# A change to a kernel

A Trainium2 kernel in Tile. Each change is traced through the code before it is run; then its result is given, and at the end why.

## The inputs

From the reference program:

~~~python
D_MODEL = 1024
BATCH = 1
SEQ = 1024
DEPTH = 1
MEM_LEN = 256
SSM_WIDTH = D_MODEL // 2
SSM_GROUP = 16
SSM_GROUPS = SSM_WIDTH // SSM_GROUP
SSM_STATE = 64
SSM_LOG_STEP_MIN = math.log(1e-3)
SSM_LOG_STEP_MAX = math.log(1e-1)
GLA_WIDTH = D_MODEL - SSM_WIDTH
GLA_HEADS = 4
GLA_DV = GLA_WIDTH // GLA_HEADS
GLA_DK = GLA_DV // 2
GLA_KEY_WIDTH = GLA_HEADS * GLA_DK
GLA_GATE_RANK = 16
GLA_TAU = 16.0
GLA_CHUNK = 16
MIX_WIDTH = SSM_WIDTH + GLA_WIDTH
IN_COLS = SSM_WIDTH + 2 * GLA_KEY_WIDTH + 2 * GLA_WIDTH + GLA_GATE_RANK
MEM_HEADS = 4
MEM_HEAD_DIM = D_MODEL // MEM_HEADS
D_FF = 4 * D_MODEL
DN_ALPHA = (2.0 * DEPTH) ** 0.25
DN_BETA = (8.0 * DEPTH) ** -0.25
LN_EPS = 1e-5
kernel_name = "hybrid_s5_gla_memxattn_deepnorm"
~~~

The reference program's inputs, by name, type and shape:

~~~text
x: float32 [1, 1024, 1024]
mem: float32 [1, 256, 1024]
emb_ln_g: float32 [1024]
emb_ln_b: float32 [1024]
mem_ln_g: float32 [1024]
mem_ln_b: float32 [1024]
w_in: float32 [1, 1024, 2064]
ssm_lam_re: float32 [1, 32, 64]
ssm_lam_im: float32 [1, 32, 64]
ssm_log_step: float32 [1, 32]
ssm_b_re: float32 [1, 32, 64, 16]
ssm_b_im: float32 [1, 32, 64, 16]
ssm_c_re: float32 [1, 32, 16, 64]
ssm_c_im: float32 [1, 32, 16, 64]
ssm_d: float32 [1, 32, 16]
w_glu: float32 [1, 512, 512]
b_glu: float32 [1, 512]
w_gate_up: float32 [1, 16, 256]
b_gate: float32 [1, 256]
gla_norm_g: float32 [1, 512]
w_out: float32 [1, 1024, 1024]
ln1_g: float32 [1, 1024]
ln1_b: float32 [1, 1024]
w_mq: float32 [1, 1024, 1024]
w_mkv: float32 [1, 1024, 2048]
w_mo: float32 [1, 1024, 1024]
ln2_g: float32 [1, 1024]
ln2_b: float32 [1, 1024]
w_ff1: float32 [1, 1024, 4096]
w_ff2: float32 [1, 4096, 1024]
ln3_g: float32 [1, 1024]
ln3_b: float32 [1, 1024]
~~~

## The kernel

This version passes the check below. Parts that the changes do not touch are left out, as marked.

~~~python
from contextlib import ExitStack
import concourse.bass as bass
import concourse.tile as tile
from concourse import mybir
from concourse._compat import with_exitstack
F32 = mybir.dt.float32
F32R = mybir.dt.float32r
I32 = mybir.dt.int32
U8 = mybir.dt.uint8
AF = mybir.ActivationFunctionType
ALU = mybir.AluOpType
AX = mybir.AxisListType
PSUM = bass.MemoryType.PSUM
DRAM = bass.MemoryType.DRAM
P = 128
D = 1024
SEQ = 1024
NT = SEQ // P
MEM = 256
NG = 32
NJ = NG // 2
SH = 16
T = 8
EPS = 1e-5
ALPHA = 2.0 ** 0.25
TAU = 16.0
LEVELS = (1, 2, 4, 8, 16, 32, 64)
MAGIC = 12582912.0
FP = 30
FA = 5
FB = 5
FT = 4
LIGHT = True
GA = 8
GB = 2.3
GC = 5
@with_exitstack
def hybrid_layer(
    ctx: ExitStack,
    tc: tile.TileContext,
    x, mem, emb_ln_g, emb_ln_b, mem_ln_g, mem_ln_b, w_in,
    ssm_lam_re, ssm_lam_im, ssm_log_step, ssm_b_re, ssm_b_im, ssm_c_re, ssm_c_im, ssm_d,
    w_glu, b_glu, w_gate_up, b_gate, gla_norm_g, w_out, ln1_g, ln1_b,
    w_mq, w_mkv, w_mo, ln2_g, ln2_b, w_ff1, w_ff2, ln3_g, ln3_b,
    out,
):
    nc = tc.nc
    V = nc.vector
    A = nc.scalar
    G = nc.gpsimd
    PE = nc.tensor
    x, mem, out = x[0], mem[0], out[0]
    w_in, w_glu, w_gate_up, w_out = w_in[0], w_glu[0], w_gate_up[0], w_out[0]
    w_mq, w_mkv, w_mo, w_ff1, w_ff2 = w_mq[0], w_mkv[0], w_mo[0], w_ff1[0], w_ff2[0]
    dram = ctx.enter_context(tc.tile_pool(name="dram", bufs=1, space=DRAM))
    h0_d = dram.tile([SEQ, D], F32, name="h0_d")
    u_d = dram.tile([512, T, P], F32, name="u_d")
    y_d = dram.tile([512, T, P], F32, name="y_d")
    gk_d = dram.tile([P, 2, SEQ], F32, name="gk_d")
    v_d = dram.tile([SEQ, 512], F32, name="v_d")
    sr_d = dram.tile([SEQ, 512], F32, name="sr_d")
    a_d = dram.tile([D, D], F32, name="a_d")
    vw_d = dram.tile([D, D], F32, name="vw_d")
    taps_d = dram.tile([NJ // 2, SH, 2, 2, 2 * P], F32, name="taps_d")
    const = ctx.enter_context(tc.tile_pool(name="const", bufs=1))
    small = ctx.enter_context(tc.tile_pool(name="small", bufs=4))
    rowp = ctx.enter_context(tc.tile_pool(name="rowp", bufs=1))
    rawp = ctx.enter_context(tc.tile_pool(name="rawp", bufs=4))
    wp = ctx.enter_context(tc.tile_pool(name="wp", bufs=5))
    arena = ctx.enter_context(tc.tile_pool(name="arena", bufs=9))
    stage = ctx.enter_context(tc.tile_pool(name="stage", bufs=2))
    psp = ctx.enter_context(tc.tile_pool(name="psp", bufs=2, space=PSUM))
    def slot(name, shape, dtype=F32):
        return arena.tile(shape, dtype, tag="s", name=name)
    def bank(tag="d", shape=(P, 512)):
        return psp.tile(list(shape), F32, tag=tag, bufs={"d": 3, "s": 3, "g": 2}[tag], name="ps_" + tag)
    def ts(e, o, i, s1, s2=None, op0=ALU.mult, op1=None):
        if s2 is None:
            e.tensor_scalar(out=o, in0=i, scalar1=s1, scalar2=None, op0=op0)
        else:
            e.tensor_scalar(out=o, in0=i, scalar1=s1, scalar2=s2, op0=op0, op1=op1)
    def tt(e, o, a, b, op):
        e.tensor_tensor(out=o, in0=a, in1=b, op=op)
    def stt(e, o, a, s, b, op0, op1):
        e.scalar_tensor_tensor(out=o, in0=a, scalar=s, in1=b, op0=op0, op1=op1)
    def act(o, i, f=AF.Copy, **kw):
        A.activation(out=o, in_=i, func=f, **kw)
    def split(hi, lo, src, scale=None, e=nc.vector):
        if scale is None:
            act(hi, src)
            tt(e, lo, src, hi.bitcast(F32), ALU.subtract)
        else:
            act(hi, src, scale=scale)
            stt(V, lo, src, scale, hi.bitcast(F32), ALU.mult, ALU.subtract)
    P3 = ((0, 0), (0, 1), (1, 0))
    def mm3(o, lhs, rhs, first, last):
        for n, (i, j) in enumerate(P3):
            PE.matmul(o, lhs(i), rhs(j), start=first and n == 0, stop=last and n == 2)
    def rsqrt(e, y, v, t):
        ts(e, y.bitcast(I32), v.bitcast(I32), -0.5, 1597463007.0, ALU.mult, ALU.add)
        for _ in range(3):
            stt(e, t, y, -0.5, y, ALU.mult, ALU.mult)
            tt(e, t, t, v, ALU.mult)
            stt(e, y, t, 1.5, y, ALU.add, ALU.mult)
    def rsqrt1(y, v, eps, t):
        vh, w = t[:, 0:1], t[:, 1:2]
        ts(V, vh, v, eps, -0.5, ALU.add, ALU.mult)
        ts(V, y.bitcast(I32), vh.bitcast(I32), -0.5, 1597463007.0 - 2.0 ** 30 - 2.0 ** 22, ALU.mult, ALU.add)
        for _ in range(3):
            stt(V, w, y, vh, y, ALU.mult, ALU.mult)
            stt(V, y, w, 1.5, y, ALU.add, ALU.mult)
    ident = const.tile([P, P], F32, name="ident")
    G.memset(ident, 0.0)
    G.affine_select(out=ident, in_=ident, compare_op=ALU.not_equal, fill=1.0, base=0,
                    pattern=[[-1, P]], channel_multiplier=1)
    def weight(src, shape, e=nc.vector):
        raw = rawp.tile(shape, F32, tag="raw", name="raw")
        nc.sync.dma_start(out=raw, in_=src)
        hl = wp.tile([P, 2] + list(shape[1:]), F32R, tag="w", name="hl")
        split(hl[:, 0], hl[:, 1], raw, e=e)
        return hl
    def wcols(src, k0, c0, e=nc.vector):
        return weight(src[k0 * P:(k0 + 2) * P, c0:c0 + 512].rearrange("(k p) n -> p k n", p=P), [P, 2, 512], e)
    def ln_rows(g, b):
        r = rowp.tile([P, 2, D], F32, tag="row", name="row")
        for i, v in enumerate((g, b)):
            if len(v.shape) == 1:
                v = v.rearrange("(o n) -> o n", o=1)
            nc.sync.dma_start(out=r[:, i, :], in_=v.to_broadcast([P, D]))
        return r
    def layer_norm(xt, rows, light=False):
        st = small.tile([P, 2, 6], F32, tag="st", name="st")
        mv = small.tile([P, 2], F32, tag="mv", name="mv")
        tq = small.tile([P, 4], F32, tag="tq", name="tq")
        for i in range(2):
            V.bn_stats(out=st[:, i, :], in_=xt[:, i * 512:(i + 1) * 512])
        V.bn_aggr(out=mv, in_=st)
        rsqrt1(tq[:, 0:1], mv[:, 1:2], EPS, tq[:, 1:3])
        lo_, hi_ = slice(0, 512), slice(512, D)
        if light:
            stt(V, xt[:, lo_], xt[:, lo_], mv[:, 0:1], rows[:, 0, lo_], ALU.subtract, ALU.mult)
            stt(V, tq[:, 3:4], mv[:, 0:1], -1.0, tq[:, 0:1], ALU.mult, ALU.mult)
            act(xt[:, hi_], xt[:, hi_], AF.Identity, scale=tq[:, 0:1], bias=tq[:, 3:4])
            tt(G, xt[:, hi_], xt[:, hi_], rows[:, 0, hi_], ALU.mult)
        else:
            stt(V, xt, xt, mv[:, 0:1], rows[:, 0, :], ALU.subtract, ALU.mult)
            act(xt[:, hi_], xt[:, hi_], scale=tq[:, 0:1])
        stt(V, xt[:, lo_], xt[:, lo_], tq[:, 0:1], rows[:, 1, lo_], ALU.mult, ALU.add)
        tt(G, xt[:, hi_], xt[:, hi_], rows[:, 1, hi_], ALU.add)
    def transposes(src_ap, dst):
        for b in range(2):
            pt = bank("s", (P, 4, P))
            for j in range(4):
                PE.transpose(pt[:, j, :], src_ap(4 * b + j), ident)
            hi, lo = dst(b)
            split(hi, lo, pt)
    mrow = slot("mrow", [P, 4, D])
    mnT = slot("mnT", [P, 2, 8, MEM], F32R)
    prm_s = slot("prm", [P, 4096])
    onerow = const.tile([1, P], F32, name="onerow")
    G.memset(onerow, 1.0)
    vecs = [prm_s[0:1, 0:D]]
    def spread(dst, src):
        for n in range(2):
            ps = bank("d")
            PE.matmul(ps, onerow, src[:, n * 512:(n + 1) * 512], start=True, stop=True)
            act(dst[:, n * 512:(n + 1) * 512], ps)
    for mt in range(2):
        nc.sync.dma_start(out=mrow[:, 2 + mt, :], in_=mem[mt * P:(mt + 1) * P, :])
        if mt == 0:
            nc.sync.dma_start(out=vecs[0], in_=mem_ln_b.rearrange("(o n) -> o n", o=1))
            nc.sync.dma_start(out=mrow[:, 0, :], in_=mem_ln_g.rearrange("(o n) -> o n", o=1).to_broadcast([P, D]))
    spread(mrow[:, 1, :], vecs[0])
    for mt in range(2):
        xm = mrow[:, 2 + mt, :]
        layer_norm(xm, mrow)
        transposes(lambda k: xm[:, k * P:(k + 1) * P],
                   lambda b: tuple(mnT[:, hl, 4 * b:4 * b + 4, mt * P:(mt + 1) * P] for hl in range(2)))
    def h0(k, hl):
        return h0T[k // 4][hl][:, k % 4, :]
    class Filler:
        def __init__(self, *streams):
            self.streams = list(streams)
        def __iter__(self):
            for z in self.streams:
                yield from z
        def run(self, us=1e9):
            while us > 0 and self.streams:
                c = next(self.streams[0], None)
                if c is None:
                    self.streams.pop(0)
                else:
                    us -= c
    def alternate(*streams):
        streams = [(iter(z), n) for z, n in streams]
        while streams:
            for z in list(streams):
                for _ in range(z[1]):
                    c = next(z[0], None)
                    if c is None:
                        streams.remove(z)
                        break
                    yield c
    def mem_w(c0):
        return [weight(w_mkv[kk * 512:(kk + 1) * 512, c0:c0 + 256].rearrange("(k p) n -> p k n", p=P), [P, 4, 256], G)
                for kk in range(2)]
    def mem_proj(ws):
        ps = bank("d", (P, 2, MEM))
        for dk in range(2):
            for k in range(8):
                mm3(ps[:, dk, :], lambda i: ws[k // 4][:, i, k % 4, dk * P:(dk + 1) * P],
                    lambda j: mnT[:, j, k, :], k == 0, k == 7)
            yield 2.6
        o = stage.tile([P, 2, 2, MEM], F32R, tag="kv", bufs=1, name="kvT")
        split(o[:, 0], o[:, 1], ps)
        return o
    def mem_load(h):
        ws = mem_w(h * 256)
        raws = []
        for ch in range(2):
            raw = rawp.tile([P, 4, 256], F32, tag="raw", name="wq")
            nc.sync.dma_start(out=raw, in_=w_mq[ch * 512:(ch + 1) * 512, h * 256:(h + 1) * 256]
                              .rearrange("(k p) n -> p k n", p=P))
            raws.append(raw)
        return ws, raws
    def mem_wqT(raw, tag):
        wq = wp.tile([P, 2, 2, 512], F32R, tag="w", name="wqT")
        for dk in range(2):
            ps = bank(tag, (P, 4, P))
            for ck in range(4):
                PE.transpose(ps[:, ck, :], raw[:, ck, dk * P:(dk + 1) * P], ident)
            split(wq[:, 0, dk, :], wq[:, 1, dk, :], ps.rearrange("p a c -> p (a c)"))
        return wq
    def mem_stream(heads, tag):
        nxt = mem_load(heads[0])
        yield 0
        for h in heads:
# ... lines 238 to 244 left out
            for r0 in range(0, D, 256):
                ps = bank("d", (P, 2, MEM))
                for c in range(2):
                    ck = r0 // P + c
                    for dk in range(2):
                        mm3(ps[:, c, :], lambda i: wq[ck // 4][:, i, dk, ck % 4 * P:(ck % 4 + 1) * P],
                            lambda j: kT[:, j, dk, :], dk == 0, dk == 1)
                st = stage.tile([P, 2, MEM], F32, tag="rt", bufs=3, name="ast")
                act(st, ps)
                nc.scalar.dma_start(out=a_d[r0:r0 + 256, h * 256:(h + 1) * 256].rearrange("(c p) m -> p c m", p=P),
                                  in_=st)
                yield 1.3
            wo = [weight(w_mo[h * 256:(h + 1) * 256, n * 512:(n + 1) * 512].rearrange("(k p) n -> p k n", p=P),
                         [P, 2, 512], G) for n in range(2)]
            vT = yield from mem_proj(ws)
# ... lines 260 to 262 left out
            for n in range(2):
                for mt in range(2):
                    ps = bank()
                    for dk in range(2):
                        mm3(ps, lambda i: vT[:, i, dk, mt * P:(mt + 1) * P], lambda j: wo[n][:, j, dk, :],
                            dk == 0, dk == 1)
                    st = stage.tile([P, 512], F32, tag="rt", bufs=3, name="vst")
                    act(st, ps)
                    r0 = h * 256 + mt * P
                    nc.scalar.dma_start(out=vw_d[r0:r0 + P, n * 512:(n + 1) * 512], in_=st)
                    yield 1.3
    def z_block(w, tok, t, epi):
        po = bank()
        for k in range(8):
            mm3(po, lambda i: tok(h0(k, i), t), lambda j: w[k // 2][:, j, k % 2, :], k == 0, k == 7)
        epi(t, po)
    def z_tm(w, tok, epi):
        for t in range(NT):
            z_block(w, tok, t, epi)
    def tok_block(ap, t):
        return ap[:, t * P:(t + 1) * P]
    def tok_stride(ap, t):
        return ap.rearrange("p (c t) -> p t c", t=T)[:, t, :]
    def load_x(th):
        for i in range(4):
            tk = th * 4 + i
            nc.sync.dma_start(out=xs[th][:, i, :], in_=x[tk * P:(tk + 1) * P, :])
    fill = Filler(mem_stream([0], "g"))
    fill.run(6)
    xs = [slot("xs0", [P, 4, D])]
    load_x(0)
    fill.run(0.5)
    rows = ln_rows(emb_ln_g, emb_ln_b)
    fill.run(3.5)
    h0T = [[slot(f"h0T{kh}{hl}", [P, 4, SEQ], F32R) for hl in range(2)] for kh in range(2)]
    fill.run()
    xs.append(slot("xs1", [P, 4, D]))
    load_x(1)
    wr = [wcols(w_in, 2 * kp, 1536, G if kp % 2 else V) for kp in range(4)]
    ng = prm_s[:, 2944:3456]
    nc.sync.dma_start(out=ng, in_=gla_norm_g.to_broadcast([P, 512]))
    ts(G, ng, ng, 0.5)
    srs = []
    def r_epi(t, po):
        th_ = stage.tile([P, 512], F32, tag="rt", bufs=3, name="rt")
        act(th_, po, AF.Tanh, scale=0.5)
        if srs:
            srs.pop()()
        stt(V, th_, th_, 1.0, po, ALU.add, ALU.mult)
        tt(G if t < NT - 2 else V, th_, th_, ng, ALU.mult)
        srs.append(lambda: nc.scalar.dma_start(out=sr_d[t * P:(t + 1) * P, :], in_=th_))
    def embed(tk):
        xt = xs[tk // 4][:, tk % 4, :]
        layer_norm(xt, rows, LIGHT)
        transposes(lambda k: xt[:, k * P:(k + 1) * P],
                   lambda b: tuple(h0T[b][hl][:, :, tk * P:(tk + 1) * P] for hl in range(2)))
        nc.scalar.dma_start(out=h0_d[tk * P:(tk + 1) * P, :], in_=xt)
    for tk in range(3):
        embed(tk)
        if tk:
            z_block(wr, tok_block, tk - 1, r_epi)
    mask = const.tile([P, 5, 64], U8, name="mask")
    mk = prm_s[:, 1792:1792 + 5 * P].rearrange("p (a t) -> p a t", a=5)
    ii, jj, xf, gt, ge = (mk[:, i, :] for i in range(5))
    ii, jj = ii.bitcast(I32), jj.bitcast(I32)
    G.iota(ii, pattern=[[1, P]], base=0, channel_multiplier=0)
    G.iota(jj, pattern=[[0, P]], base=0, channel_multiplier=1)
    tt(V, gt, ii, jj, ALU.is_gt)
    tt(V, ii, ii, jj, ALU.bitwise_xor)
    tt(V, xf, ii, gt, ALU.mult)
    def right(ap, s, two):
        return ap.rearrange("p (n w s) -> p n w s", w=2, s=s)[:, :, two, :]
    for li, s in enumerate(LEVELS[:5]):
        ts(V, ge, xf, float(s), op0=ALU.is_ge)
        stt(V, mask[:, li, :].rearrange("p (n s) -> p n s", s=s), right(xf, s, 1), float(2 * s),
            right(ge, s, 1), ALU.is_lt, ALU.mult)
    scr = prm_s[:, 0:1024].rearrange("p (a j) -> p a j", j=NJ)
    scr_n = [0]
    def pt(n=1):
        i = scr_n[0]
        scr_n[0] += n
        return scr[:, i, :] if n == 1 else scr[:, i:i + n, :]
    e = V
    pm = stage.tile([P, P], F32, tag="cn", name="pm")
    lst = const.tile([P, 2], F32, name="lst")
    G.memset(pm, 0.0)
    nc.sync.dma_start(out=pm[0:16, :], in_=ssm_lam_re[0].rearrange("(j g) p -> j (g p)", g=2))
    nc.sync.dma_start(out=pm[32:48, :], in_=ssm_lam_im[0].rearrange("(j g) p -> j (g p)", g=2))
    nc.sync.dma_start(out=lst[64:80, :], in_=ssm_log_step[0].rearrange("(j g) -> j g", g=2))
    G.tensor_copy(out=pm[64:80, :].rearrange("j (g p) -> j g p", g=2),
                  in_=lst[64:80, :].unsqueeze(2).to_broadcast([16, 2, 64]))
    pps = bank("g")
    PE.transpose(pps[:, 0:P], pm, ident)
    prm = pt(6)
    V.tensor_copy(prm.rearrange("p a j -> p (a j)"), pps[:, 0:96])
    lr, li, ls = prm[:, 0, :], prm[:, 2, :], prm[:, 4, :]
    cps = bank("g", (P, 4, P))
    for ri, c in enumerate((ssm_c_re, ssm_c_im)):
        for jh in range(2):
            cn = stage.tile([P, P], F32, tag="cn", name="cn")
            for g in range(2):
                nc.sync.dma_start(out=cn[:, g * 64:(g + 1) * 64],
                                  in_=c[0].rearrange("(j g) h p -> g j h p", g=2)[g, jh * 8:(jh + 1) * 8])
            PE.transpose(cps[:, ri * 2 + jh, :], cn, ident)
    cst = prm_s[:, 2432:2944]
    V.tensor_copy(cst, cps.rearrange("p a b -> p (a b)"))
    for tk in range(3, NT):
        embed(tk)
        z_block(wr, tok_block, tk - 1, r_epi)
    wup = [prm_s[0:32, z:z + P] for z in (2304, 3968)]
    for a in range(2):
        for r in range(2):
            nc.sync.dma_start(out=wup[a][16 * r:16 * r + 16, :], in_=w_gate_up[:, a * P:(a + 1) * P])
    bgate = const.tile([P, 2], F32, name="bgate")
    nc.sync.dma_start(out=bgate, in_=b_gate.rearrange("o (t p) -> p (o t)", p=P))
    wg_raw = stage.tile([P, 8, 16], F32, tag="cn", name="wg_raw")
    nc.sync.dma_start(out=wg_raw, in_=w_in[:, 2048:2064].rearrange("(k p) n -> p k n", p=P))
    wg = wp.tile([P, 8, 32], F32R, tag="w", name="wg")
    split(wg[:, :, 0:16], wg[:, :, 16:32], wg_raw)
    glr = [prm_s[0:32, z:z + 512] for z in (1792, 3456)]
    for th in range(2):
        po = bank()
        for k in range(8):
            for j in range(2):
                PE.matmul(po[0:32, :], wg[:, k, :], h0(k, j)[:, th * 512:(th + 1) * 512],
                          start=k == 0 and j == 0, stop=k == 7 and j == 1)
        act(glr[th], po[0:32])
    z_block(wr, tok_block, NT - 1, r_epi)
    srs.pop()()
    def gate(th, a):
        po = bank("s")
        PE.matmul(po, wup[a], glr[th], start=True, stop=True)
        t1, t2 = (stage.tile([P, 512], F32, tag="rt", bufs=3, name="gst") for _ in range(2))
        act(t1, po, AF.Abs, bias=bgate[:, a:a + 1])
        act(t1, t1, AF.Exp, scale=-1.0)
        act(t1, t1, AF.Ln, bias=1.0)
        ts(V, t2, po, bgate[:, a:a + 1], 0.0, ALU.add, ALU.min)
        tt(V, t2, t2, t1, ALU.subtract)
        nc.sync.dma_start(out=gk_d[:, a, th * 512:(th + 1) * 512], in_=t2)
    gates = [(th, a) for th in range(2) for a in range(2)]
    par = rowp.tile([P, 2176], F32, tag="row", name="par")
    par_n = [0]
    def keep(*dims):
        n = 1
        for d in dims:
            n *= d
        o = par_n[0]
        par_n[0] += n
        names = "abcd"[:len(dims)]
        return par[:, o:o + n].rearrange("p (" + " ".join(names) + ") -> p " + " ".join(names),
                                         **dict(zip(names, dims)))
    C2 = keep(2, NJ, SH)
    V.tensor_copy(C2.rearrange("p r j h -> p (r j h)"), cst)
    Dt, e2 = keep(NJ), keep(SH)
    for gl in range(2):
        pr_ = slice(64 * gl, 64 * gl + SH)
        nc.sync.dma_start(out=Dt[pr_], in_=ssm_d[0].rearrange("(j g) h -> g h j", g=2)[gl])
        G.tensor_copy(out=e2[pr_], in_=ident[pr_, pr_])
    LOG2E, LN2H, LN2L = 1.4426950408889634, 0.693359375, -2.12194440e-4
    etmp = [pt() for _ in range(6)]
    def exp_parts(z):
        zc, n, r, em, sc, kk = etmp
        ex, ex1 = pt(), pt()
        ts(e, zc, z, 88.0, -90.0, ALU.min, ALU.max)
        ts(e, n, zc, LOG2E, MAGIC, ALU.mult, ALU.add)
        ts(e, n, n, MAGIC, op0=ALU.subtract)
        stt(e, r, n, -LN2H, zc, ALU.mult, ALU.add)
        stt(e, r, n, -LN2L, r, ALU.mult, ALU.add)
        ts(e, em, r, 1.0 / 5040)
        for c in (1.0 / 720, 1.0 / 120, 1.0 / 24, 1.0 / 6, 0.5, 1.0):
            stt(e, em, em, c, r, ALU.add, ALU.mult)
        ts(e, kk, n, 127.0, 0.0, ALU.add, ALU.max)
        ts(e, sc.bitcast(I32), kk, 8388608.0)
        stt(e, ex, em, 1.0, sc, ALU.add, ALU.mult)
        tt(e, em, em, sc, ALU.mult)
        stt(e, ex1, sc, -1.0, em, ALU.add, ALU.add)
        return ex, ex1
    def cmul(e, o_re, o_im, a_re, a_im, b_re, b_im, t):
        tt(e, o_re, a_re, b_re, ALU.mult)
        tt(e, t, a_im, b_im, ALU.mult)
        tt(e, o_re, o_re, t, ALU.subtract)
        tt(e, o_im, a_re, b_im, ALU.mult)
        tt(e, t, a_im, b_re, ALU.mult)
        tt(e, o_im, o_im, t, ALU.add)
    step, _ = exp_parts(ls)
    zre, zim = pt(), pt()
    tt(e, zre, lr, step, ALU.mult)
    tt(e, zim, li, step, ALU.mult)
    mag, mag1 = exp_parts(zre)
    kk, hh, x2, sn, cm1, cs = (pt() for _ in range(6))
    ts(e, kk, zim, 0.15915494309189535, MAGIC, ALU.mult, ALU.add)
    ts(e, kk, kk, MAGIC, op0=ALU.subtract)
    src = zim
    for c in (6.28125, 0.0019350051879882812, 3.0199159819e-07):
        stt(e, hh, kk, -c, src, ALU.mult, ALU.add)
        src = hh
    ts(e, hh, hh, 0.5)
    tt(e, x2, hh, hh, ALU.mult)
    f = [1.0]
    for i in range(1, 18):
        f.append(f[-1] * i)
    ts(e, sn, x2, -1.0 / f[15])
    for i, sg in ((13, 1), (11, -1), (9, 1), (7, -1), (5, 1), (3, -1)):
        stt(e, sn, sn, sg / f[i], x2, ALU.add, ALU.mult)
    stt(e, sn, sn, 1.0, hh, ALU.add, ALU.mult)
    ts(e, cs, x2, 1.0 / f[16])
    for i, sg in ((14, -1), (12, 1), (10, -1), (8, 1), (6, -1), (4, 1), (2, -1)):
        stt(e, cs, cs, sg / f[i], x2, ALU.add, ALU.mult)
    ts(e, cs, cs, 1.0, op0=ALU.add)
    stt(e, cm1, sn, -2.0, sn, ALU.mult, ALU.mult)
    stt(e, sn, sn, 2.0, cs, ALU.mult, ALU.mult)
    ts(e, cs, cm1, 1.0, op0=ALU.add)
    pw = keep(2, 9, NJ)
    tw = pt(4)
# ... lines 477 to 481 left out
    while n < 8:
        bc = [pw[:, r, n, :].unsqueeze(1).to_broadcast([P, n, NJ]) for r in range(2)]
        cmul(e, pw[:, 0, n + 1:2 * n + 1, :], pw[:, 1, n + 1:2 * n + 1, :],
             pw[:, 0, 1:n + 1, :], pw[:, 1, 1:n + 1, :], bc[0], bc[1], tw[:, 0:n, :])
# ... lines 486 to 498 left out
    for Et, cnt in ((E0, 16), (E1, 8)):
# ... lines 500 to 502 left out
        while n < cnt:
            bc = [z.unsqueeze(1).to_broadcast([P, n, NJ]) for z in (pr, pi_)]
            cmul(e, Et[:, 0, n:2 * n, :], Et[:, 1, n:2 * n, :], Et[:, 0, 0:n, :], Et[:, 1, 0:n, :],
                 bc[0], bc[1], te[:, 0:n, :])
            o = (pt(), pt())
            cmul(e, o[0], o[1], pr, pi_, pr, pi_, tw[:, 0, :])
            pr, pi_ = o
            n *= 2
    nre, den, fre, fim = (pt() for _ in range(4))
    tt(e, nre, mag1, cs, ALU.mult)
    tt(e, nre, nre, cm1, ALU.add)
    tt(e, den, lr, lr, ALU.mult)
    tt(e, fre, li, li, ALU.mult)
    tt(e, den, den, fre, ALU.add)
    V.reciprocal(den, den)
    aim = pw[:, 1, 1, :]
    tt(e, fre, nre, lr, ALU.mult)
    tt(e, hh, aim, li, ALU.mult)
    tt(e, fre, fre, hh, ALU.add)
    tt(e, fre, fre, den, ALU.mult)
    tt(e, fim, aim, lr, ALU.mult)
    tt(e, hh, nre, li, ALU.mult)
    tt(e, fim, fim, hh, ALU.subtract)
    tt(e, fim, fim, den, ALU.mult)
    Bb = keep(2, NJ, SH)
    b2 = prm_s[:, 1024:1792].rearrange("p (r j h) -> p r j h", r=3, j=NJ)
    for ri, b in enumerate((ssm_b_re, ssm_b_im)):
        nc.sync.dma_start(out=b2[:, ri], in_=b[0].rearrange("(j g) p h -> (g p) j h", g=2))
    cmul(G, Bb[:, 0], Bb[:, 1], b2[:, 0], b2[:, 1], fre.unsqueeze(2).to_broadcast([P, NJ, SH]),
         fim.unsqueeze(2).to_broadcast([P, NJ, SH]), b2[:, 2])
    NB = 2
    class Batch:
        def __init__(self, bt):
            self.bt = bt
            sa = slot("s5", [P, 4096])
            def region(o, pat, **kw):
                n = 1
                for v in kw.values():
                    n *= v
                return sa[:, o:o + n].rearrange(pat, **kw)
            self.uT = region(0, "p (g c) -> p g c", g=2 * NB, c=P)
            self.Mt = region(512, "p (g j n) -> p g j n", j=NB, g=2, n=P)
            self.Wt = region(1024, "p (r j n) -> p r j n", r=2, j=NB, n=P)
            self.wtmp = region(1536, "p (r j n) -> p r j n", r=2, j=NB, n=P)
            self.Sz = region(1024, "p (g j c) -> p g j c", j=NB, g=2, c=P)
            self.rot = region(2048, "p (r j c) -> p r j c", r=2, j=NB, c=P)
            self.rs = region(2560, "p (r j c) -> p r j c", r=2, j=NB, c=P)
            self.Vt = region(3072, "p (g j t h) -> p g j t h", g=2, j=NB, t=9, h=SH)
            self.tmp = region(3648, "p (j c) -> p j c", j=NB, c=P)
            self.tmp9 = [region(z, "p (j t h) -> p j t h", j=NB, t=9, h=SH) for z in (2560, 3648)]
            self.Bz = region(3936, "p (g j h) -> p g j h", g=2, j=NB, h=SH)
    rows2 = [slice(0, 64), slice(64, 128)]
    def s5_t0(b):
        j0 = b.bt * NB
        js = slice(j0, j0 + NB)
        shp = [P, NB, T, SH]
        p_ = [pw[:, r, 0:8, js].rearrange("p t j -> p j t")[:, :, ::-1].unsqueeze(3).to_broadcast(shp) for r in range(2)]
        q_ = [Bb[:, r, js, :].unsqueeze(2).to_broadcast(shp) for r in range(2)]
        w_ = [b.wtmp[:, r].rearrange("p j (t h) -> p j t h", t=T) for r in range(2)]
        t_ = [b.rs[:, r].rearrange("p j (t h) -> p j t h", t=T) for r in range(2)]
        for e, r in ((V, 0), (G, 1)):
# ... lines 564 to 566 left out
        shp9 = [P, NB, 9, SH]
        p_ = [pw[:, r, :, js].rearrange("p t j -> p j t").unsqueeze(3).to_broadcast(shp9) for r in range(2)]
        q_ = [C2[:, r, js, :].unsqueeze(2).to_broadcast(shp9) for r in range(2)]
        for r in range(2):
            tt(V, b.tmp9[0], q_[0], p_[r], ALU.mult)
            tt(G, b.tmp9[1], q_[1], p_[1 - r], ALU.mult)
            for gl in range(2):
                o, t0, t1 = (z.rearrange("p j t h -> p (j t h)")
                             for z in (b.Vt[rows2[r], gl], b.tmp9[0][rows2[gl]], b.tmp9[1][rows2[gl]]))
                if r:
                    stt(V, o, t0, -1.0, t1, ALU.mult, ALU.subtract)
                else:
                    tt(V, o, t0, t1, ALU.subtract)
                G.tensor_copy(out=b.Bz[rows2[r], gl], in_=Bb[rows2[gl], r, js, :])
        shc = [P, NB, 8, 16]
        ea = [E1[:, r, :, js].rearrange("p a j -> p j a").unsqueeze(3).to_broadcast(shc) for r in range(2)]
        eb = [E0[:, r, :, js].rearrange("p a j -> p j a").unsqueeze(2).to_broadcast(shc) for r in range(2)]
        rv = [b.rot[:, r].rearrange("p j (a b) -> p j a b", a=8) for r in range(2)]
        cmul(G, rv[0], rv[1], ea[0], ea[1], eb[0], eb[1], b.tmp.rearrange("p j (a b) -> p j a b", a=8))
    def s5_t1(b):
        wps = bank("g", (P, 2 * NB, P))
        for r in range(2):
            for j in range(NB):
                PE.transpose(wps[:, r * NB + j, :], b.wtmp[:, r, j, :], ident)
        act(b.Wt.rearrange("p r j n -> p (r j n)"), wps.rearrange("p a n -> p (a n)"))
    def s5_t2(b):
        j0 = b.bt * NB
        tps = bank("g", (P, NB, P))
        taps = b.rs.rearrange("p r j c -> p (r j c)").rearrange("p (j n) -> p j n", j=NB)
        G.memset(taps[0:80, :, 0:P], 0.0)
        for gl in range(2):
            pr_ = slice(64 * gl, 64 * gl + SH)
            for j in range(NB):
                PE.matmul(tps[pr_, j, :], b.Bz[:, gl, j, :], b.Vt[:, gl, j, 0:8, :].rearrange("p t h -> p (t h)"),
                          start=True, stop=True)
            act(taps[pr_, :, P:2 * P], tps[pr_])
            for j in range(NB):
# ... lines 604 to 606 left out
        for gl in range(2):
            nc.sync.dma_start(out=td[:, gl], in_=taps[64 * gl:64 * gl + SH])
        for t in range(T):
            nc.sync.dma_start(out=b.Mt[t * SH:(t + 1) * SH].rearrange("h g j n -> h (g j) n"),
                              in_=td.rearrange("h g j n -> h (g j) n")[:, :, P - t * SH:2 * P - t * SH])
    def s5_m1(b):
        for g in range(2 * NB):
            r0 = (2 * b.bt * NB + g) * SH
            nc.sync.dma_start(out=b.uT[:, g, :], in_=u_d[r0:r0 + SH].rearrange("h t c -> t h c"))
    def s5_m2(b):
        js = slice(b.bt * NB, b.bt * NB + NB)
        rs, rot, tmp, Sz = b.rs, b.rot, b.tmp, b.Sz
        bps = bank("s", (P, 2, NB, P))
        for j in range(NB):
            for gl in range(2):
                for r in range(2):
                    PE.matmul(bps[gl * 64:gl * 64 + 64, r, j, :], b.Wt[:, r, j, gl * 64:gl * 64 + 64],
                              b.uT[:, 2 * j + gl, :], start=True, stop=True)
        tt(V, rs[:, 0], bps[:, 0], rot[:, 0], ALU.mult)
        tt(V, tmp, bps[:, 1], rot[:, 1], ALU.mult)
# ... lines 627 to 629 left out
        tt(V, rs[:, 1], rs[:, 1], tmp, ALU.subtract)
        act(tmp, m8[:, js].unsqueeze(2).to_broadcast([P, NB, P]))
        G.memset(tmp[:, :, 0:1], 0.0)
        for r in range(2):
# ... lines 634 to 644 left out
    def s5_m3(b):
        yps = bank("s", (P, 2 * NB, P))
        for j in range(NB):
            for gl in range(2):
                g = 2 * j + gl
                PE.matmul(yps[:, g, :], b.Mt[:, gl, j, :], b.uT[:, g, :], start=True, stop=False)
                PE.matmul(yps[:, g, :], b.Vt[:, gl, j, 1:9, :].rearrange("p t h -> p (t h)"), b.Sz[:, gl, j, :],
                          start=False, stop=True)
        gl1 = b.rs.rearrange("p r j c -> p (r j) c")
        act(gl1, yps, AF.Square)
        ts(V, gl1, gl1, 0.044715, 1.0, ALU.mult, ALU.add)
        tt(V, gl1, gl1, yps, ALU.mult)
        act(gl1, gl1, AF.Tanh, scale=0.7978845608028654)
        stt(V, gl1, gl1, 1.0, yps, ALU.add, ALU.mult)
        for g in range(2 * NB):
            r0 = (2 * b.bt * NB + g) * SH
            nc.sync.dma_start(out=y_d[r0:r0 + SH].rearrange("h t c -> t h c"), in_=gl1[:, g, :])
    NBT = NJ // NB
    bat = {}
    def s5(stage_, i):
        if i < NBT:
            if stage_ is s5_t0:
                bat[i] = Batch(i)
            stage_(bat[i])
# ... lines 669 to 672 left out
    def z_fm(w, fo, th):
        po = bank()
        for k in range(8):
            mm3(po, lambda i: w[k // 2][:, i, k % 2, fo * P:(fo + 1) * P],
                lambda j: h0(k, j)[:, th * 512:(th + 1) * 512], k == 0, k == 7)
        return po
    def z_stream():
        wu = [wcols(w_in, 2 * kp, 0) for kp in range(4)]
        yield 0
        wqk = []
        for fo in range(4):
            us = stage.tile([P, T, P], F32, tag="kv", bufs=1, name="us")
# ... lines 685 to 695 left out
        for fo in range(4):
            for th in range(2):
                po = z_fm(wqk, fo, th)
                act(qk[:, fo, th * 512:(th + 1) * 512], po, scale=0.125 if fo < 2 else 1.0)
                if fo == 3:
                    wv += [wcols(w_in, 2 * kp, 1024) for kp in (2 * th, 2 * th + 1)]
                yield 5.1
        for t in range(NT):
            po = bank()
            for k in range(8):
                mm3(po, lambda i: tok_block(h0(k, i), t), lambda j: wv[k // 2][:, j, k % 2, :], k == 0, k == 7)
            vs = stage.tile([P, 512], F32, tag="rt", bufs=3, name="vs")
# ... lines 708 to 736 left out
    dc, o = {}, 0
    for s in LEVELS + (P,):
        w = 2 * SEQ // s
        dc[s] = g1[:, o:o + w].rearrange("p (a t) -> p a t", a=2)
        o += w
    dc_all = g1[:, 0:o]
    nc.sync.dma_start(out=dc[1], in_=gk_d)
    for s in LEVELS:
        pair = dc[s].rearrange("p a (n w) -> p a n w", w=2)
        tt(V, dc[2 * s], pair[:, :, :, 0], pair[:, :, :, 1], ALU.add)
    act(dc_all, dc_all, AF.Exp, scale=1.0 / TAU)
    Y = [slot(f"Y{i}", [P, 4, SEQ]) for i in range(2)]
# ... lines 749 to 751 left out
    bglu = const.tile([P, 4], F32, name="bglu")
    nc.sync.dma_start(out=bglu, in_=b_glu.rearrange("o (k p) -> p (o k)", p=P))
    ts(G, bglu, bglu, 0.5)
    def glu_stream():
        wgl = [wcols(w_glu, 2 * kp, 0) for kp in range(2)]
        for k in range(4):
            nc.sync.dma_start(out=Y[0][:, k, :], in_=y_d[k * P:(k + 1) * P].rearrange("f t c -> f (t c)"))
            split(glu_s[0][:, k, :], glu_s[1][:, k, :], Y[0][:, k, :])
        yield 0
        for fo in range(4):
            for th in range(2):
                cs_ = slice(th * 512, (th + 1) * 512)
                po = bank()
                for k in range(4):
                    mm3(po, lambda i: wgl[k // 2][:, i, k % 2, fo * P:(fo + 1) * P], lambda j: glu_s[j][:, k, cs_],
                        k == 0, k == 3)
                sg = sg_[th]
                act(sg, po, AF.Tanh, scale=0.25, bias=bglu[:, fo:fo + 1])
                stt(V, Y[0][:, fo, cs_], sg, 1.0, Y[0][:, fo, cs_], ALU.add, ALU.mult)
                yield 2.6
    fill = Filler(alternate((glu_stream(), 1), (fill, 1)))
    fill.run(GA)
    rw = rowp.tile([P, 2048], F32, tag="row", name="rw")
    Q = g2.rearrange("p (a h t) -> p a h t", a=2, h=2)
    K = qk[:, 2:4, :]
    Am = g3.rearrange("p (c h t) -> p c h t", c=8, h=4)
    S = rw[:, 0:256].rearrange("p (a v) -> p a v", a=2)
# ... lines 779 to 783 left out
    hrow = [slice(0, 64), slice(64, 128)]
    def pick(ap, s, two):
        return ap.rearrange("p a (n w s) -> p a n w s", w=2, s=s)[:, :, :, two, :]
    def scores(c, s, po):
        for a in range(2):
            xr = Q[:, a, :, c * P:(c + 1) * P].rearrange("p h (n w s) -> p h n w s", w=2, s=s)[:, :, :, 1, :]
            PE.matmul(po[:, 2 * a:2 * a + 2], K[:, a, c * P:(c + 1) * P], xr, start=True, stop=True)
    prod = y1f[:, 0:2048].rearrange("p (a t) -> p a t", a=2)
    ones2 = const.tile([P, 2], F32, name="ones2")
# ... lines 793 to 795 left out
    def diagonal(hb):
# ... lines 797 to 799 left out
        tt(G, prod[:, :, tb], qk[:, 0:2, tb], K[:, :, tb], ALU.mult)
        po = bank("g", (P, 4, 2, 2))
        for c in range(4):
            for a in range(2):
                PE.matmul(po[:, c, a, :], prod[:, a, (4 * hb + c) * P:(4 * hb + c + 1) * P], ones2, start=True, stop=True)
        dg = small.tile([P, 16], F32, tag="dg", bufs=2, name="dg")
        V.tensor_copy(dg, po.rearrange("p c a h -> p (c a h)"))
        tt((G, V)[hb], Am[:, 4 * hb:4 * hb + 4].rearrange("p c h t -> p (c h) t"),
           ident.unsqueeze(1).to_broadcast([P, 16, P]), dg.unsqueeze(2).to_broadcast([P, 16, P]), ALU.mult)
    def level(hb, li, s):
        for cp in range(2 * hb, 2 * hb + 2):
            ps = bank("g", (P, 2, 4, 64))
# ... lines 812 to 833 left out
    for li, s in enumerate(LEVELS):
# ... lines 835 to 837 left out
    class Act:
        def __init__(self, name):
            self.t, self.name = {}, name
        def __call__(self, kh, th):
            if (kh, th) not in self.t:
                self.t[kh, th] = slot(f"{self.name}{kh}{th}", [P, 2, 4, 512], F32R)
            return self.t[kh, th]
        def lhs(self, k, i, t):
            return self(k // 4, t // 4)[:, i, k % 4, (t % 4) * P:(t % 4 + 1) * P]
        def rhs(self, k, j, th):
            return self(k // 4, th)[:, j, k % 4, :]
        def dst(self, t):
            return lambda b: tuple(self(b, t // 4)[:, hl, :, (t % 4) * P:(t % 4 + 1) * P] for hl in range(2))
    v_ = [qk[:, 0, z:z + 512] for z in (0, 512)]
    sr_ = [qk[:, 1, z:z + 512] for z in (0, 512)]
    def gla_load(tk):
        nc.sync.dma_start(out=v_[tk % 2], in_=v_d[tk * P:(tk + 1) * P, :])
        nc.sync.dma_start(out=sr_[tk % 2], in_=sr_d[tk * P:(tk + 1) * P, :])
    def gla_keys(tk):
        kp_ = bank("s", (P, 2, P))
        for a in range(2):
            PE.transpose(kp_[:, a, :], K[:, a, tk * P:(tk + 1) * P], ident)
        act(ktm_[tk % 2].rearrange("p (a d) -> p a d", a=2), kp_)
    def gla_chunk(tk):
# ... lines 862 to 878 left out
        sq = small.tile([P, 12], F32, tag="sq", name="sq")
# ... lines 880 to 886 left out
    def gla_out(tk):
        yp = bank("s", (P, 4, P))
        for h in range(4):
            PE.transpose(yp[:, h, :], on_[tk % 2][:, h * P:(h + 1) * P], ident)
        act(Y[1][:, :, tk * P:(tk + 1) * P], yp)
    ya = Act("y")
    def y_split(kh, th):
        for k in range(4):
            hi, lo = (ya(kh, th)[:, i, k, :] for i in range(2))
            if kh:
                split(hi, lo, Y[1][:, k, th * 512:(th + 1) * 512])
            else:
                hi, lo = (z.rearrange("p (c t) -> p c t", t=T) for z in (hi, lo))
                src = Y[0][:, k, :].rearrange("p (t c) -> p c t", t=T)[:, th * 64:(th + 1) * 64, :]
                split(hi, lo, src, scale=0.25)
    gla_load(0)
    gla_keys(0)
    for tk in range(NT + 1):
# ... lines 905 to 917 left out
    def flush(keep=0):
        while len(late) > keep:
            late.pop(0)()
    def dense(a, wsrc, epi, lag, w=None):
        for n in range(2):
            if n or w is None:
                w = [wcols(wsrc, 2 * kp, n * 512, V if n else G) for kp in range(4)]
            for t in range(NT):
                po = bank()
                for k in range(8):
                    mm3(po, lambda i: a.lhs(k, i, t), lambda j: w[k // 2][:, j, k % 2, :], k == 0, k == 7)
                flush(lag - 1)
                epi(n, t, po)
    R = [slot(f"R{th}", [P, 4, D]) for th in range(2)]
    def res(t):
        return R[t // 4][:, t % 4, :]
    for t in range(NT):
        nc.sync.dma_start(out=res(t), in_=h0_d[t * P:(t + 1) * P, :])
    def post_norm(nxt, rows):
        def epi(n, t, po):
            r = res(t)[:, n * 512:(n + 1) * 512]
            stt(V, r, r, ALPHA, po, ALU.mult, ALU.add)
            if n == 0:
                late.append(lambda: None)
            else:
                layer_norm(res(t), rows)
                late.append(lambda: transposes(lambda k: res(t)[:, k * P:(k + 1) * P], nxt.dst(t)))
        return epi
# ... lines 946 to 948 left out
    def softmax_epi(n, t, po):
        sm = small.tile([P, 3, 2], F32, tag="sm", name="sm")
        V.reduce_max(out=sm[:, 0, :], in_=po.rearrange("p (h m) -> p h m", h=2), axis=AX.X)
        ts(V, sm[:, 0, :], sm[:, 0, :], -1.0 / 16.0)
        pr_ = stage.tile([P, 2, MEM], F32, tag="rt", bufs=3, name="prob")
# ... lines 954 to 958 left out
        def tail():
            pt_ = bank("s", (P, 4, P))
            for b in range(4):
                PE.transpose(pt_[:, b, :], pr_[:, b // 2, (b % 2) * P:(b % 2 + 1) * P], ident)
            hi, lo = pa.dst(t)(n)
            split(hi, lo, pt_)
# ... lines 965 to 969 left out
    NGRP = 16
    def up_begin(g):
        gT = slot("gT", [P, 2, 2, SEQ], F32R)
        w1 = [weight(w_ff1[:, fc * P:(fc + 1) * P].rearrange("(k p) n -> p k n", p=P), [P, 8, P], V if g > 1 else G)
              for fc in (2 * g, 2 * g + 1)]
        return gT, w1
    def up_half(gT, w1, th):
        for f_ in range(2):
            po = bank()
            for k in range(8):
                mm3(po, lambda i: w1[f_][:, i, k, :], lambda j: h2.rhs(k, j, th), k == 0, k == 7)
            rl = stage.tile([P, 512], F32, tag="rt", bufs=3, name="rl")
            act(rl, po, AF.Relu)
            tt(G, rl, rl, rl, ALU.mult)
            split(gT[:, f_, 0, th * 512:(th + 1) * 512], gT[:, f_, 1, th * 512:(th + 1) * 512], rl)
    def down(gs, gTs):
        ws = [weight(w_ff2[fc * P:(fc + 1) * P, :], [P, D]) for g in gs for fc in (2 * g, 2 * g + 1)]
        for t in range(NT):
            st = small.tile([P, 2, 6], F32, tag="st", name="st")
# ... lines 989 to 1002 left out
    def last_norm(t, st):
        mv = small.tile([P, 2], F32, tag="mv", name="mv")
        tq = small.tile([P, 4], F32, tag="tq2", name="tq2")
        V.bn_aggr(out=mv, in_=st)
# ... lines 1007 to 1042 left out
_INS = ['x', 'mem', 'emb_ln_g', 'emb_ln_b', 'mem_ln_g', 'mem_ln_b', 'w_in', 'ssm_lam_re', 'ssm_lam_im',
# ... lines 1044 to 1046 left out
_OUTS = [((1, 1024, 1024), 'float32')]
def kernel(**inputs):
# ... lines 1049 to 1055 left out
    for name in _INS:
# ... lines 1057 to 1060 left out
        args.append(nc.dram_tensor(f"in_{name}_dram", a.shape, _mybir.dt.from_np(a.dtype), kind="ExternalInput").ap())
    for i, (shape, dtype) in enumerate(_OUTS):
        dt = _mybir.dt.from_np(_np.dtype(dtype))
        args.append(nc.dram_tensor(f"out_{i}_dram", shape, dt, kind="ExternalOutput").ap())
# ... lines 1065 to 1070 left out
~~~

## The check

Each version is built for the chip and then run in the instruction-level simulator with its race detector on. The run must end, and the outputs must be finite and agree with the reference within bounds. A version can fail by a data race, a semaphore race, a deadlock, NaN or inf, wrong values, a read of memory that it has not written, or a refusal by the build. The simulator fills memory that was never written with NaN and refuses most reads of bytes that still belong to an earlier tile. Tile gives a tile its slot at its first write; tiles of one tag take their slots in the order in which the code first writes them, while other ready work may be reordered; a deadlock over slots is found when the kernel is built.

## Change 1, to the kernel above

~~~diff
--- before.py
+++ after.py
@@ -30,7 +30,10 @@
 FA = 5
 FB = 5
 FT = 4
-LIGHT = True
+LIGHT = 255
+ACTS = 170
+MODE = 0
+MW = 3
 GA = 8
 GB = 2.3
 GC = 5
@@ -128,13 +131,21 @@
                 v = v.rearrange("(o n) -> o n", o=1)
             nc.sync.dma_start(out=r[:, i, :], in_=v.to_broadcast([P, D]))
         return r
-    def layer_norm(xt, rows, light=False):
-        st = small.tile([P, 2, 6], F32, tag="st", name="st")
+    def layer_norm(xt, rows, light=False, junk=None):
         mv = small.tile([P, 2], F32, tag="mv", name="mv")
         tq = small.tile([P, 4], F32, tag="tq", name="tq")
-        for i in range(2):
-            V.bn_stats(out=st[:, i, :], in_=xt[:, i * 512:(i + 1) * 512])
-        V.bn_aggr(out=mv, in_=st)
+        if junk is None:
+            st = small.tile([P, 2, 6], F32, tag="st", name="st")
+            for i in range(2):
+                V.bn_stats(out=st[:, i, :], in_=xt[:, i * 512:(i + 1) * 512])
+            V.bn_aggr(out=mv, in_=st)
+        else:
+            sm = small.tile([P, 2], F32, tag="sm2", name="sm2")
+            act(junk, xt, AF.Identity, accum_out=sm[:, 0:1])
+            ts(V, sm[:, 0:1], sm[:, 0:1], -1.0 / D)
+            act(junk, xt, AF.Square, bias=sm[:, 0:1], accum_out=sm[:, 1:2])
+            ts(V, mv, sm, -1.0)
+            ts(V, mv[:, 1:2], sm[:, 1:2], 1.0 / D)
         rsqrt1(tq[:, 0:1], mv[:, 1:2], EPS, tq[:, 1:3])
         lo_, hi_ = slice(0, 512), slice(512, D)
         if light:
@@ -157,23 +168,15 @@
     mrow = slot("mrow", [P, 4, D])
     mnT = slot("mnT", [P, 2, 8, MEM], F32R)
     prm_s = slot("prm", [P, 4096])
-    onerow = const.tile([1, P], F32, name="onerow")
-    G.memset(onerow, 1.0)
-    vecs = [prm_s[0:1, 0:D]]
-    def spread(dst, src):
-        for n in range(2):
-            ps = bank("d")
-            PE.matmul(ps, onerow, src[:, n * 512:(n + 1) * 512], start=True, stop=True)
-            act(dst[:, n * 512:(n + 1) * 512], ps)
+    junk = prm_s[:, 0:D]
     for mt in range(2):
         nc.sync.dma_start(out=mrow[:, 2 + mt, :], in_=mem[mt * P:(mt + 1) * P, :])
         if mt == 0:
-            nc.sync.dma_start(out=vecs[0], in_=mem_ln_b.rearrange("(o n) -> o n", o=1))
-            nc.sync.dma_start(out=mrow[:, 0, :], in_=mem_ln_g.rearrange("(o n) -> o n", o=1).to_broadcast([P, D]))
-    spread(mrow[:, 1, :], vecs[0])
+            for i, v in enumerate((mem_ln_g, mem_ln_b)):
+                nc.sync.dma_start(out=mrow[:, i, :], in_=v.rearrange("(o n) -> o n", o=1).to_broadcast([P, D]))
     for mt in range(2):
         xm = mrow[:, 2 + mt, :]
-        layer_norm(xm, mrow)
+        layer_norm(xm, mrow, junk=junk if mt else None)
         transposes(lambda k: xm[:, k * P:(k + 1) * P],
                    lambda b: tuple(mnT[:, hl, 4 * b:4 * b + 4, mt * P:(mt + 1) * P] for hl in range(2)))
     def h0(k, hl):
@@ -202,7 +205,7 @@
                         break
                     yield c
     def mem_w(c0):
-        return [weight(w_mkv[kk * 512:(kk + 1) * 512, c0:c0 + 256].rearrange("(k p) n -> p k n", p=P), [P, 4, 256], G)
+        return [weight(w_mkv[kk * 512:(kk + 1) * 512, c0:c0 + 256].rearrange("(k p) n -> p k n", p=P), [P, 4, 256], V if MW >> kk & 1 else G)
                 for kk in range(2)]
     def mem_proj(ws):
         ps = bank("d", (P, 2, MEM))
@@ -313,7 +316,7 @@
         srs.append(lambda: nc.scalar.dma_start(out=sr_d[t * P:(t + 1) * P, :], in_=th_))
     def embed(tk):
         xt = xs[tk // 4][:, tk % 4, :]
-        layer_norm(xt, rows, LIGHT)
+        layer_norm(xt, rows, LIGHT >> tk & 1, junk if ACTS >> tk & 1 else None)
         transposes(lambda k: xt[:, k * P:(k + 1) * P],
                    lambda b: tuple(h0T[b][hl][:, :, tk * P:(tk + 1) * P] for hl in range(2)))
         nc.scalar.dma_start(out=h0_d[tk * P:(tk + 1) * P, :], in_=xt)
@@ -321,21 +324,6 @@
         embed(tk)
         if tk:
             z_block(wr, tok_block, tk - 1, r_epi)
-    mask = const.tile([P, 5, 64], U8, name="mask")
-    mk = prm_s[:, 1792:1792 + 5 * P].rearrange("p (a t) -> p a t", a=5)
-    ii, jj, xf, gt, ge = (mk[:, i, :] for i in range(5))
-    ii, jj = ii.bitcast(I32), jj.bitcast(I32)
-    G.iota(ii, pattern=[[1, P]], base=0, channel_multiplier=0)
-    G.iota(jj, pattern=[[0, P]], base=0, channel_multiplier=1)
-    tt(V, gt, ii, jj, ALU.is_gt)
-    tt(V, ii, ii, jj, ALU.bitwise_xor)
-    tt(V, xf, ii, gt, ALU.mult)
-    def right(ap, s, two):
-        return ap.rearrange("p (n w s) -> p n w s", w=2, s=s)[:, :, two, :]
-    for li, s in enumerate(LEVELS[:5]):
-        ts(V, ge, xf, float(s), op0=ALU.is_ge)
-        stt(V, mask[:, li, :].rearrange("p (n s) -> p n s", s=s), right(xf, s, 1), float(2 * s),
-            right(ge, s, 1), ALU.is_lt, ALU.mult)
     scr = prm_s[:, 0:1024].rearrange("p (a j) -> p a j", j=NJ)
     scr_n = [0]
     def pt(n=1):
@@ -530,6 +518,21 @@
         nc.sync.dma_start(out=b2[:, ri], in_=b[0].rearrange("(j g) p h -> (g p) j h", g=2))
     cmul(G, Bb[:, 0], Bb[:, 1], b2[:, 0], b2[:, 1], fre.unsqueeze(2).to_broadcast([P, NJ, SH]),
          fim.unsqueeze(2).to_broadcast([P, NJ, SH]), b2[:, 2])
+    mask = const.tile([P, 5, 64], U8, name="mask")
+    mk = prm_s[:, 0:5 * P].rearrange("p (a t) -> p a t", a=5)
+    ii, jj, xf, gt, ge = (mk[:, i, :] for i in range(5))
+    ii, jj = ii.bitcast(I32), jj.bitcast(I32)
+    G.iota(ii, pattern=[[1, P]], base=0, channel_multiplier=0)
+    G.iota(jj, pattern=[[0, P]], base=0, channel_multiplier=1)
+    tt(V, gt, ii, jj, ALU.is_gt)
+    tt(V, ii, ii, jj, ALU.bitwise_xor)
+    tt(V, xf, ii, gt, ALU.mult)
+    def right(ap, s, two):
+        return ap.rearrange("p (n w s) -> p n w s", w=2, s=s)[:, :, two, :]
+    for li, s in enumerate(LEVELS[:5]):
+        ts(V, ge, xf, float(s), op0=ALU.is_ge)
+        stt(V, mask[:, li, :].rearrange("p (n s) -> p n s", s=s), right(xf, s, 1), float(2 * s),
+            right(ge, s, 1), ALU.is_lt, ALU.mult)
     NB = 2
     class Batch:
         def __init__(self, bt):
~~~

### Trace

1. The hunks, in order.
 a. `LIGHT = 255`, `ACTS = 170`, `MODE = 0`, `MW = 3`: Python constants, no buffer. `MODE` is not used in the printed lines.
 b. `layer_norm` gains `junk`. With it, `bn_stats`/`bn_aggr` give way to two ScalarE passes that write `junk` ([P, 1024]) and accumulate into `sm`, tag `sm2` in pool `small`.
 c. `onerow`, `vecs` and `spread` go. `junk = prm_s[:, 0:D]` is added, and `mem_ln_b` is broadcast by DMA into `mrow[:, 1, :]`. One tag `d` PSUM user goes.
 d. The memory norm passes `junk` for `mt` = 1.
 e. `mem_w` picks V or G by the bits of `MW`.
 f. `embed` takes a light bit and a junk bit per token block.
 g. The mask construction leaves its old place (`prm_s` columns 1792..2431).
 h. It returns after the `Bb` cmul, with scratch `prm_s[:, 0:640]`.

2. Constants. `LIGHT >> tk & 1` parses as `(LIGHT >> tk) & 1`, and 255 gives 1 for tk 0..7, as `True` did. 170 is 10101010 in binary, so junk is passed for tk = 1, 3, 5, 7. `MW >> kk & 1` with 3 gives 1 for kk = 0 and 1, so both weight splits use V for `tt(e, lo, src, hi.bitcast(F32), ALU.subtract)`. That is a legal SBUF subtract, and only the engine changes.

3. Arithmetic of the new branch. The first pass leaves the row sum in `sm[:, 0:1]`, and `ts(V, sm[:, 0:1], sm[:, 0:1], -1.0 / D)` makes it -mean. The second computes Square(x - mean) and accumulates the sum S in `sm[:, 1:2]`. `ts(V, mv, sm, -1.0)` gives (mean, -S), then `ts(V, mv[:, 1:2], sm[:, 1:2], 1.0 / D)` gives variance S/1024. `rsqrt1` reads `mv[:, 1:2]` afterwards. Both columns of `sm` are written before `mv` is formed. ScalarE takes a [128,1] bias and can give an accumulator output, as the Trainium skill's "ScalarE: Activation LUTs" states. The statistic itself is right.

4. Does the missing `spread` leave `mrow[:, 1, :]` unwritten? The loop `for i, v in enumerate((mem_ln_g, mem_ln_b))` writes rows 0 and 1 before the norms, and rows 2 and 3 hold `mem`. All four have a writer. `onerow` and `vecs` have no other printed use.

5. Slots of tag `s`. First writes now come as mrow, mnT (transposes of mt = 0), then prm through `junk` at mt = 1. Then follow xs0, the four h0T tiles and xs1. That is 3 + 1 + 4 + 1 = 9, equal to `bufs=9`. The swap of mnT and prm needs no release, since none of the nine reuses a slot. The `small` growth is four tiny buffers, against 512 bytes dropped with `onerow`.

6. Who else uses `prm_s` columns 0..1023? Calls to `layer_norm` with junk write all 1024 columns twice. At mt = 1 and tk = 1 nothing live is there: `ng` lies at 2944..3455, and `scr` is not yet written. Those two calls are harmless.

7. What about tk = 3, 5, 7? The code order after tk = 2 is:
 - `scr = prm_s[:, 0:1024].rearrange("p (a j) -> p a j", j=NJ)`;
 - `prm = pt(6)`, which with `scr_n[0]` = 0 is rows 0..5 of 16 floats, i.e. columns 0..95;
 - `V.tensor_copy(prm.rearrange("p a j -> p (a j)"), pps[:, 0:96])`, which writes them;
 - `lr, li, ls = prm[:, 0, :], prm[:, 2, :], prm[:, 4, :]`, columns 0..15, 32..47 and 64..79, views only;
 - `for tk in range(3, NT): embed(tk)`.
 At tk = 3, `act(junk, xt, AF.Identity, ...)` writes columns 0..1023, and the Square pass writes them again. tk = 4 takes `bn_stats`, tk = 5 repeats the overwrite, tk = 6 does not, tk = 7 overwrites last. Columns 0..95 lie inside 0..1023.

8. Is anything restored or read in between? The next readers are `step, _ = exp_parts(ls)`, `tt(e, zre, lr, step, ALU.mult)` and `tt(e, zim, li, step, ALU.mult)`, all after the loop in code order. No printed line between copies the parameters or rewrites columns 0..95. `cst` is at 2432..2943 and survives; `pps` is not read again. The overlap is within one tile, so Tile's dependency tracking orders the writes in code order: V copy, junk writes, then reads. It is therefore not a race but a dependable overwrite of live parameters. `lr`, `li` and `ls` hold (x - mean)^2 of token rows 896..1023.

9. Are the results finite? All three become non-negative; the real part should be a decay rate and the log step negative. The scale of x is not printed. With entries of order one, `ls` averages 1 and is often 4 or more, so `step` reaches tens or hundreds over 128 × 16 values. `zre = lr * step` is then positive, often beyond 11. `ts(e, zc, z, 88.0, -90.0, ALU.min, ALU.max)` caps a single exponential near 1.65e38, but not its powers.

10. Powers. `while n < 8` multiplies the entries of `pw` up to power 8. A magnitude above e^11.1 to the eighth passes 3.4e38, and at the cap the square overflows already. `tt(e, o_re, o_re, t, ALU.subtract)` in `cmul` then meets inf - inf, giving NaN. Even moderate growth explodes: `m8` is spread by `act(tmp, m8[:, js]...)` over 128 chunk positions; its definition and the scan are left out, so this route is not relied on. `pw` feeds `Vt` and `Wt` through `p_`, and those feed matmuls that mix all rows into `yps`, so a NaN spreads to the output. If x were tiny (squares near 1e-4), `step` would be near 1 and the result finite but wrong.

11. Moved mask block. Its only printed readers come later, in left-out lines. `mk` covers columns 0..639 after `cmul(G, Bb...)`, which reads `fre` and `fim` from `scr`; the tile's write-after-read tracking orders the iota behind the earlier reads of the columns it overwrites. Whether `m8` sits in `scr` is in left-out lines 486 to 498, so no finding rests there. Each mask plane is written before it is read: `ii`, `jj`, `gt`, `xf`, then `ge` inside the loop.

12. Weighing. The statistics, memory rows, slots and engine switches close. The overwrite of `prm` by `junk` at tk = 3, 5 and 7 occurs on every schedule, and it destroys the SSM eigenvalues and steps. A pass is excluded unless an unseen line reloads them, and none of the gaps lies between the loop and the first reads. The first symptom is NaN or inf for inputs of ordinary scale, met in the power table long before the outputs are compared. Finite wrong values are the alternative if x is small. The forecast is NaN or inf.

Verdict before the run: it produces NaN or inf (chance of passing: 2 in 100).

### Result

The version produced NaN or inf.

~~~text
NonfiniteError: par_1082 has 85 nonfinite elements, 4.150390625%
~~~

## Trying a fix

Steps 7 and 8 found it: `junk` at columns 0..1023 overwrites `prm` at 0..95. The message's 4.150390625% is 85 of 2048 = 128 × 16 elements, one `NJ` plane of `par`; likely the first doubling of `pw`, as in step 10. Columns 1024..2047 are unused until the embeds end.

~~~diff
--- before.py
+++ after.py
@@ -169,5 +169,5 @@
     mnT = slot("mnT", [P, 2, 8, MEM], F32R)
     prm_s = slot("prm", [P, 4096])
-    junk = prm_s[:, 0:D]
+    junk = prm_s[:, 1024:1024 + D]
     for mt in range(2):
         nc.sync.dma_start(out=mrow[:, 2 + mt, :], in_=mem[mt * P:(mt + 1) * P, :])
~~~

`junk` now ends at column 2047, below `cst` at 2432 and `ng` at 2944. Its later overlaps are `glr[0]` from 1792 and `b2` at 1024..1791, both first written after the last embed and ordered by tile tracking. No buffer grows. The remaining risk is the moved mask scratch at 0..639, if a left-out line keeps a live value in `scr`; the space left in `par` suggests that `m8` lies there instead. A pass is likely. Chance of passing: 90 in 100.

The patched version passed the check.

The run confirms that `junk` at columns 1024..2047 closes the fault; the patched version was not run on a chip. The patch cures it and gives up no part of the change. Moving `scr` instead would need another free range. That `m8` lies in `par` was a guess at left-out lines; the pass shows only that the moved mask scratch does no harm the check can see.

## Why change 1 failed

The rule comes from the code: scratch must not overlap values still to be read. Before the change, `bn_stats` and `bn_aggr` wrote only small tiles of their own, and `vecs` was read by `spread` before `scr` was filled, so no `embed` touched the parameters. The code's order, which Tile keeps for these overlapping accesses within the tile, gives the overwrite, so a chip would compute with the same ruined parameters.

The trace in hindsight. The forecast was right. Steps 7 and 8 decided it. Step 5 has one false detail: `load_x(1)` stands before the first `embed`, so xs1 is first written before the four h0T tiles, not after them. The count of nine against `bufs=9` is unchanged, so the finding stands. Step 11 speaks of printed readers of the mask in left-out lines; in fact no printed line reads `mask` after it is built.

Step 9 rested on a guess about the scale of x. The result settles that: the inputs were large enough to overflow, so the finite alternative is closed. Step 10's spread of NaN to the output was not run, as the check stopped at `par`. Step 11 left `m8` open, in left-out lines; the failing run does not bear on it, but the patched version keeps the moved mask block with scratch in columns 0..639 and passed, so the move did no harm there that the check can see.

To carry over. When a change adds a scratch output inside a shared tile, list every column range of that tile and check, for each call including those in later loops, that no value written before the call in the columns it overwrites is still to be read after it. Dependency tracking within the tile orders such an overwrite but does not prevent it.
